# A change to a kernel

A Trainium2 kernel in Tile for eight cores. Each change is traced through the code before it is run; then its result is given, and at the end why.

## The inputs

From the reference program:

~~~python
D_MODEL = 1024
BATCH = 1
SEQ = 512
DEPTH = 1
D_MIX = D_MODEL
D_NSA = D_MIX // 2
D_CONV = D_MIX - D_NSA
HEAD_DIM = 64
N_HEADS = D_NSA // HEAD_DIM
N_KV = 2
REP = N_HEADS // N_KV
KV_W = N_KV * HEAD_DIM
N_GATES = 3 * N_HEADS
D_IN = D_NSA + 6 * KV_W + N_GATES + 3 * D_CONV
L_CMP = 32
S_CMP = 16
L_SLC = 64
N_SEL = 16
WINDOW = 512
Q_BLOCK = 128
CMP_HIDDEN = 256
CONV_W = 3
D_FF = 2816
N_BUCKETS = 32
MAX_DIST = 128
RMS_EPS = 1e-6
NEG = -1e30
FORCE_BONUS = 1e4
kernel_name = "hybrid_nsa_shortconv_convffn_block"
_drawn_inputs = setup_float32
def setup_float32(seed: int = 0) -> dict:
    key = jax.random.key(0)
    ks = jax.random.split(key, 20)
    def nrm(k, shape, scale):
        return jax.random.normal(k, shape, jnp.float32) * scale
    return {
        'x': nrm(ks[0], (BATCH, SEQ, D_MODEL), 1.0),
        'norm_mix_pre': 1.0 + nrm(ks[1], (DEPTH, D_MODEL), 0.05),
        'norm_mix_post': 1.0 + nrm(ks[2], (DEPTH, D_MODEL), 0.05),
        'norm_ffn_pre': 1.0 + nrm(ks[3], (DEPTH, D_MODEL), 0.05),
        'norm_ffn_post': 1.0 + nrm(ks[4], (DEPTH, D_MODEL), 0.05),
        'w_in': nrm(ks[5], (DEPTH, D_MODEL, D_IN), D_MODEL ** -0.5),
        'pe_cmp_k': nrm(ks[6], (DEPTH, L_CMP, HEAD_DIM), 0.5),
        'pe_cmp_v': nrm(ks[7], (DEPTH, L_CMP, HEAD_DIM), 0.5),
        'w_cmp_k1': nrm(ks[8], (DEPTH, L_CMP * HEAD_DIM, CMP_HIDDEN), (L_CMP * HEAD_DIM) ** -0.5),
        'w_cmp_k2': nrm(ks[9], (DEPTH, CMP_HIDDEN, HEAD_DIM), CMP_HIDDEN ** -0.5),
        'w_cmp_v1': nrm(ks[10], (DEPTH, L_CMP * HEAD_DIM, CMP_HIDDEN), (L_CMP * HEAD_DIM) ** -0.5),
        'w_cmp_v2': nrm(ks[11], (DEPTH, CMP_HIDDEN, HEAD_DIM), CMP_HIDDEN ** -0.5),
        'rel_bias': nrm(ks[12], (N_HEADS, N_BUCKETS), 0.5),
        'conv_mix_w': nrm(ks[13], (DEPTH, CONV_W, D_CONV), CONV_W ** -0.5),
        'w_out': nrm(ks[14], (DEPTH, D_MIX, D_MODEL), D_MIX ** -0.5),
        'w_ffn_up': nrm(ks[15], (DEPTH, D_MODEL, 2 * D_FF), D_MODEL ** -0.5),
        'ffn_conv_w': nrm(ks[16], (DEPTH, CONV_W, 2 * D_FF), CONV_W ** -0.5),
        'w_ffn_down': nrm(ks[17], (DEPTH, D_FF, D_MODEL), D_FF ** -0.5),
    }
def setup_float32(seed=0):
    import zlib
    import numpy as np
    out = dict(_drawn_inputs(seed))
    spreads = {}
    factors = {'pe_cmp_k': 3.597}
    for name, (base, spread) in spreads.items():
        noise = np.random.default_rng([zlib.crc32(name.encode()), seed]).standard_normal(out[name].shape)
        drawn = base * np.exp(spread * noise) if base else spread * noise
        out[name] = jnp.asarray(drawn.astype(out[name].dtype))
    for name, factor in factors.items():
        out[name] = (out[name] * factor).astype(out[name].dtype)
    return out
def setup_inputs():
    return {k: jnp.asarray(v).astype(jnp.bfloat16) for k, v in setup_float32(0).items()}
~~~

## The kernel

This version passes the check below. Parts that the changes do not touch are left out, as marked.

~~~python
import math
import ml_dtypes
import numpy as np
from concourse import bass, mybir
from concourse.libnrt import PhysicalAddress
from concourse.replica_groups import logical_to_physical_core_id
BF = mybir.dt.bfloat16
F32 = mybir.dt.float32
ACT = mybir.ActivationFunctionType
ALU = mybir.AluOpType
AX = mybir.AxisListType.X
GROUPS = [list(range(8))]
NEG = -1e30
EPS = 1e-6
NE = 992
NL = 383
D_FF = 2816
QUART = D_FF // 4
NT = 6
def input_shard_spec():
    every = ("core_a", "core_b", "hbm")
    return {
        "rel_bias": (every, None),
        "w_cmp_k1": (None, ("core_b", "hbm"), None),
        "w_cmp_v1": (None, ("core_b", "hbm"), None),
        "pe_cmp_k": (None, ("core_b", "hbm"), None),
        "pe_cmp_v": (None, ("core_b", "hbm"), None),
        "w_ffn_down": (None, ("core_b", "hbm"), None),
        "conv_mix_w": (None, None, every),
    }
def bucket(dist):
    d = np.maximum(dist, 0)
    df = np.maximum(d, 1).astype(np.float64)
    large = 16 + (np.log(df / 16) / math.log(128 / 16) * 16 + 1e-9).astype(np.int64)
    return np.where(d < 16, d, np.minimum(large, 31))
def one_hot_rows():
    dist = np.concatenate([np.arange(NE) - 511, 255 - np.arange(NL)])
    rows = np.zeros((33, NE + NL), np.float32)
    ok = dist >= 0
    rows[bucket(dist), np.arange(dist.size)] = 1.0
    rows[31, :] -= 1.0
    rows[:, ~ok] = 0.0
    rows[32, ~ok] = 1.0
    return rows
def bc(ap, dim, n):
    ap = ap.unsqueeze(dim)
    shape = list(ap.shape)
    shape[dim] = n
    return ap.broadcast_to(shape)
def kernel(tc, ins, outs):
    nc = tc.nc
    V, A, G, T, SP = nc.vector, nc.scalar, nc.gpsimd, nc.tensor, nc.sync
    out = outs[0]
    consts = np.zeros((128, 385), np.float32)
    consts[:, 0:128] = np.eye(128)
    consts[:, 128:256] = (np.arange(128)[:, None] % 32 == np.arange(128)[None, :] % 32) / 1024.0
    consts[:, 257:385] = np.eye(128)[::-1]
    consts[:, 256] = np.arange(128) >= 31
# ... lines 59 to 70 left out
    ):
        def bank(dtype=F32, cols=512, name="bk"):
            return ps.tile([128, cols], dtype, name=name, tag="b", bufs=4)
        def bank_e(dtype=F32, cols=512, name="be"):
            return ps.tile([128, cols], dtype, name=name, tag="e", bufs=4)
        def bank_d(dtype=F32, cols=512, name="bd"):
            return ps.tile([128, cols], dtype, name=name, tag="e", bufs=4)
        x_in = ins["x"]
        xt = [sb.tile([128, 1024], BF, name=f"xt{i}") for i in range(4)]
        cst = sb.tile([128, 385], BF, name="cst")
        ident = cst[:, 0:128]
        flip = cst[:, 257:385]
        flip31 = cst[0:31, 354:385]
        oh = sb.tile([33, NE + NL], BF, name="oh")
        gv = sb.tile([35, 128], BF, name="gv")
        tabc = sb.tile([33, 1], BF, name="tabc")
        pe_sb = sb.tile([8, 128], BF, name="pe_sb")
        mk = sb.tile([128, 16], BF, name="mk")
        G.memset(tabc[:], NEG)
        G.dma_start(tabc[0:32, :], ins["rel_bias"][0, :].rearrange("(p o) -> p o", o=1))
        A.dma_start(gv[0:8, :], ins["norm_mix_pre"][0, :].rearrange("(k p) -> k p", p=128))
        A.preload_act_table_set("natural_log_exp_and_others")
        SP.dma_start(cst[:], c_dram[:])
        for i in range(4):
            SP.dma_start(xt[i][:], x_in[0, 128 * i : 128 * i + 128, :])
        SP.dma_start(oh[:], oh_dram[:])
        pid = nc.partition_id()
        grp = pid // 4
        q4 = pid % 4
        w_in = ins["w_in"]
        wf = sb.tile([128, 8, 4, 128], BF, name="wf")
        wt = sb.tile([128, 8, 141], BF, name="wt")
        V.memset(wt[:, :, 64:65], 0.0)
        w1 = sb.tile([128, 8, 256], BF, name="w1")
        w2 = sb.tile([128, 2, 2, 64], BF, name="w2")
        def cols(c0, n):
            return w_in[0, :, bass.ds(c0, n)].rearrange("(k p) c -> p k c", p=128)
        kvo = grp * 64
        SP.dma_start(wf[:, :, 1, 0:64], cols(kvo + 768, 64))
        SP.dma_start(wf[:, :, 1, 64:128], cols(kvo + 1024, 64))
        SP.dma_start(wf[:, :, 2, 0:64], cols(pid * 64, 64))
        SP.dma_start(wf[:, :, 2, 64:128], cols(pid * 64 + 1304, 64))
        SP.dma_start(wf[:, :, 0, 0:64], cols(kvo + 512, 64))
        SP.dma_start(wf[:, :, 0, 64:128], cols(kvo + 640, 64))
        G.dma_start(pe_sb[:, 0:64], ins["pe_cmp_k"][0, :, :])
        G.dma_start(pe_sb[:, 64:128], ins["pe_cmp_v"][0, :, :])
        G.dma_start(gv[8:16, :], ins["norm_mix_post"][0, :].rearrange("(k p) -> k p", p=128))
        G.dma_start(gv[16:24, :], ins["norm_ffn_pre"][0, :].rearrange("(k p) -> k p", p=128))
        G.dma_start(gv[24:27, 64:128], ins["conv_mix_w"][0, :, :])
        G.dma_start(gv[24:27, 0:64], ins["conv_mix_w"][0, :, :])
        G.dma_start(mk[:], core_dram[bass.ds(pid, 1), :].broadcast_to([128, 16]))
        xo = sb.tile([68, 1024], BF, name="xo")
        gb = sb.tile([128, 256], BF, name="gb")
        wo = sb.tile([128, 8, 1024], BF, name="wo")
        wov = ins["w_out"][0].rearrange("(s r p) c -> s p r c", s=2, p=64)
        fcw = sb.tile([3, 2, QUART], BF, name="fcw")
        wup = sb.tile([128, 8, 2, QUART], BF, name="wup")
        wdn = sb.tile([128, NT, 1024], BF, name="wdn")
        wd = ins["w_ffn_down"][0]
        def behind(one, after):
            tc.add_manual_dep(
                one.ins,
                after.ins.name,
                mybir.DependencyInfo(mybir.DependencyClass.Sync, mybir.DependencyReason.DATA),
                reason="bulk loads give way to exchanges",
            )
        own = grp * 8 + q4
        def cmp_loads(after):
            first = SP.dma_start(w1[0:64], ins["w_cmp_k1"][0].rearrange("(l d) h -> d l h", d=64))
            behind(first, after)
            SP.dma_start(w1[64:128], ins["w_cmp_v1"][0].rearrange("(l d) h -> d l h", d=64))
        def more_loads(after):
            for h, c0 in ((0, 896), (1, 1152)):
                behind(SP.dma_start(wt[:, :, 65 * h : 65 * h + 64], cols(kvo + c0, 64)), after)
            behind(SP.dma_start(wt[:, :, 129:141], cols(grp * 12 + 1280, 12)), after)
            first = SP.dma_start(wf[:, :, 3, 0:64], cols(pid * 64 + 2328, 64))
            behind(first, after)
            SP.dma_start(wf[:, :, 3, 64:128], cols(pid * 64 + 1816, 64))
            SP.dma_start(w2[:, 0], ins["w_cmp_k2"][0].rearrange("(r p) d -> p r d", p=128))
            SP.dma_start(w2[:, 1], ins["w_cmp_v2"][0].rearrange("(r p) d -> p r d", p=128))
            SP.dma_start(xo[2:34, :], x_in[0, bass.ds(own * 32, 32), :])
            SP.dma_start(xo[0:2, :], x_in[0, bass.ds(((own + 15) % 16) * 32 + 30, 2), :])
            SP.dma_start(xo[34:68, :], x_in[0, bass.ds(own * 32 + 126, 34), :])
            bulk = []
            def bulk_dma(dst, src):
                one = SP.dma_start(dst, src)
                if len(bulk) >= 4:
                    behind(one, bulk[-4])
                bulk.append(one)
            for r in range(0, 8, 2):
                for h in range(2):
                    bulk_dma(wo[64 * h : 64 * h + 64, r : r + 2], wov[h][:, r : r + 2])
            for s in range(2):
                SP.dma_start(fcw[:, s], ins["ffn_conv_w"][0, :, bass.ds(q4 * QUART + s * D_FF, QUART)])
            for n in range(3):
                up_load(n, bulk_dma)
        def up_load(n, issue):
            c0, sd, k = 352 * (n // 4), n // 2 % 2, 4 * (n % 2)
            return issue(
                wup[:, k : k + 4, sd, c0 : c0 + 352],
                ins["w_ffn_up"][0, k * 128 : k * 128 + 512, bass.ds(q4 * QUART + (sd * D_FF + c0), 352)].rearrange(
                    "(k p) c -> p k c", p=128
                ),
            )
        gT = sb.tile([128, 28], F32, name="gT")
        onesd = sb.tile([128, 128], BF, name="onesd")
        V.memset(onesd[:], 1.0 / 1024.0)
        wrm = sb.tile([128, 512], BF, name="wrm")
        V.memset(wrm[:], 0.0)
        def warm(n, c=512):
            p_w = bank_d(name="p_w")
            for _ in range(n):
                T.matmul(p_w[:, 0:c], onesd[:], wrm[:, 0:c], start=True, stop=True)
        epst = sb.tile([128, 1], F32, name="epst")
        V.memset(epst[:], EPS)
        one1 = sb.tile([128, 1], F32, name="one1")
        V.memset(one1[:], 1.0)
        tiny = sb.tile([1, 8], F32, name="tiny")
        def rsqrt(dst, ms, scale=1.0):
            A.activation(dst, ms, ACT.Ln, bias=epst[:], scale=scale)
            A.activation(dst, dst, ACT.Exp, scale=-0.5)
        QA = sb.tile([128, 3, 512], BF, name="QA")
        KA = sb.tile([128, 2, 512], BF, name="KA")
        KC = sb.tile([128, 31], BF, name="KC")
        VA = sb.tile([128, 4, 129], BF, name="VA")
        VC = sb.tile([31, 65], BF, name="VC")
        z = sb.tile([128, 516], BF, name="z")
        b_g = sb.tile([128, 514], BF, name="b_g")
        warm(1)
        p_gt = bank_d(BF, 1024, "p_gt")
        T.transpose(p_gt[:, 0:8], gv[0:8, :], cst[0:8, 0:8])
        V.memset(KA[64:128], 0.0)
        V.memset(KA[64:65], 1.0)
        V.memset(KC[64:128], 0.0)
        V.memset(KC[64:65], 1.0)
        V.memset(VC[:, 64:65], 1.0)
        V.memset(z[64:128, 0:4], 0.0)
        V.memset(b_g[64:128, 0:2], 0.0)
        xg = sb.tile([128, 8, 512], BF, name="xg")
        ss = sb.tile([128, 4], F32, name="ss")
        rs = sb.tile([128, 4], F32, name="rs")
        p_xs = {}
        def x_turn(i):
            for hf in range(2):
                p_x = (bank_e if hf else bank)(BF, 1024, "p_x")
                for k in range(4):
                    T.transpose(p_x[:, k * 128 : k * 128 + 128], xt[i][:, (hf * 4 + k) * 128 : (hf * 4 + k) * 128 + 128], ident)
                p_xs[i, hf] = p_x
        def x_square(i):
            junk = wk.tile([128, 1024], BF, name="junk")
            A.activation(junk[:], xt[i][:], ACT.Square, accum_out=ss[:, i : i + 1])
        def x_evac(i, hf):
            if hf and i == 2:
                for k in range(4):
                    A.activation(
                        xg[:, 4 + k, i * 128 : i * 128 + 128], p_xs[i, 1][:, k * 128 : k * 128 + 128], ACT.Copy, scale=gT[:, 4 + k : 5 + k]
                    )
            else:
                V.tensor_tensor(
                    xg[:, hf * 4 : hf * 4 + 4, i * 128 : i * 128 + 128],
                    p_xs[i, hf][:, 0:512].rearrange("p (k t) -> p k t", k=4),
                    bc(gT[:, hf * 4 : hf * 4 + 4], 2, 128),
                    ALU.mult,
                )
        V.tensor_copy(gT[:, 0:8], p_gt[:, 0:8])
        lr_sb = sb.tile([1, NE + NL], BF, name="lr_sb")
        def bias_row(c0, n):
            p_l = bank_d(name="p_l")
            T.matmul(p_l[0:1, 0:n], tabc[:], oh[:, c0 : c0 + n], start=True, stop=True)
            return lambda: A.copy(lr_sb[:, c0 : c0 + n], p_l[0:1, 0:n])
        W = sb.tile([128, 256], BF, name="W")
        WcT = sb.tile([31, 512], BF, name="WcT")
        lap = lr_sb[:]
        pst = lap.ap[0][0]
        for i in range(4):
            if i < 3:
                x_square(i)
            x_turn(i)
            x_evac(i, 0)
            x_evac(i, 1)
        bias_row(NE, NL)()
        G.dma_start(W[:], bass.AP(lap.tensor, lap.offset + NE, [[pst, 1], [1, 128], [1, 256]]))
        x_square(3)
        warm(2)
        def to_quad(cc, pieces):
            for arm in tc.SwitchCoreId([mybir.EngineType.Pool], n=128):
                me = arm.logical % 8
                base = arm.logical - me % 4
                for moves, sem in pieces:
                    sends = []
                    w = 4 // len(moves)
                    for m in range(4):
                        pa = PhysicalAddress.from_phys(logical_to_physical_core_id(base + m), node_id=arm.node_id_4)
                        for j, (src, dst) in enumerate(moves):
                            sends.append(
                                bass.RemoteDMATransfer(
                                    dma_engine_mask=((1 << w) - 1) << (4 * m + w * j),
                                    srcs=[src],
                                    dsts=[bass.Dst(dst(me % 4), rid=pa.rid, pnc=pa.pnc, write_sem=sem.sem)],
                                )
                            )
                    cc.remote_dma_fused(sends)
        mine = bass.ds(q4 * 128, 128)
        ownA = sb.tile([128, 128], BF, name="ownA")
        ownK = sb.tile([128, 128], BF, name="ownK")
        ownV = sb.tile([128, 141], BF, name="ownV")
        allA = sb.tile([128, 4, 128], BF, name="allA")
        allK = sb.tile([128, 4, 128], BF, name="allK")
        allV = sb.tile([128, 4, 141], BF, name="allV")
        rsqrt(rs[:], ss[:], 1.0 / 1024.0)
        dg = sb.tile([128, 4, 128], BF, name="dg")
        G.memset(QA[64:128], 0.0)
        R = sb.tile([128, 512], BF, name="R")
        def project(gi):
            p = bank(name="p_g")
            for k in range(8):
                T.matmul(p[:], wf[:, k, gi, :], xg[:, k, :], start=(k == 0), stop=(k == 7))
            return p
        def own_kv(gi):
            p = bank_e(name="p_kv")
            for k in range(8):
                T.matmul(p[:, 0:128], wf[:, k, gi, :], xg[:, k, mine], start=(k == 0), stop=(k == 7))
            return p
        def share(src, dst, name):
            with tc.collective(replica_groups=GROUPS, shared_outs=[dst[:]], sems=1, stream=name) as cc:
                to_quad(cc, [([(src[:], lambda m: dst[:, m])], cc.sems[0])])
                cc.wait_inc(cc.sems[0], 16, acquire=[dst[:]])
        p = own_kv(1)
        cmp_loads(V.tensor_copy(ownK[:], p[:, 0:128]))
        share(ownK, allK, "kk")
        V.tensor_tensor(dg[:], bc(ident, 1, 4), bc(rs[:], 2, 128), ALU.mult)
        pq = bank(name="p_g")
        for k in range(8):
            if k == 6:
                p_R = bank_d(name="p_R")
                T.matmul(p_R[:], onesd[:], dg[:].rearrange("p i t -> p (i t)"), start=True, stop=True)
                A.activation(R[:], p_R[:], ACT.Copy, scale=1024.0)
            T.matmul(pq[:], wf[:, k, 2, :], xg[:, k, :], start=(k == 0), stop=(k == 7))
        p = own_kv(0)
        more_loads(A.copy(ownA[:], p[:, 0:128]))
        share(ownA, allA, "ka")
        V.scalar_tensor_tensor(QA[0:64, 0, :], pq[0:64, :], 0.125, R[0:64, :], ALU.mult, ALU.mult)
        for c0 in (0, 512):
            bias_row(c0, min(512, NE - c0))()
        G.dma_start(WcT[:], bass.AP(lap.tensor, lap.offset, [[pst, 1], [16, 31], [1, 512]]))
        def own_values():
            p = bank_e(name="p_kv")
            for k in range(8):
                T.matmul(p[:, 0:141], xg[:, k, mine], wt[:, k, :], start=(k == 0), stop=(k == 7))
            A.copy(ownV[:], p[:, 0:141])
        p_pe = bank_d(BF, 1024, "p_pe")
        T.transpose(p_pe[:, 0:8], pe_sb[:], cst[0:8, 0:8])
        peT = sb.tile([128, 8], BF, name="peT")
        A.copy(peT[:], p_pe[:, 0:8])
        p_g2 = bank_d(BF, 1024, "p_g2")
        T.transpose(p_g2[:, 0:27], gv[0:27, :], cst[0:27, 0:27])
        A.copy(gT[:, 8:27], p_g2[:, 8:27])
        gTb = sb.tile([128, 8], BF, name="gTb")
        A.copy(gTb[:], p_g2[:, 16:24])
        g1b = sb.tile([128, 8], BF, name="g1b")
        A.copy(g1b[:], p_g2[:, 8:16])
        g1s = sb.tile([128, 8], F32, name="g1s")
        g1w = sb.tile([128, 8, 128], BF, name="g1w")
        cwd = sb.tile([128, 3, 64], BF, name="cwd")
        mx = sb.tile([128, 4, 3], BF, name="mx")
        p_ss = {}
        def scores(a):
            p_a = {}
            for i in range(4):
                n = 128 * (i + 1)
                if i != 1:
                    p_s = bank(name="p_s")
                o_ap = p_s[:, 128 : 128 + n] if i == 1 else p_s[:, 0:n]
                p_a[i] = o_ap
                T.matmul(o_ap, QA[:, a, i * 128 : i * 128 + 128], KA[:, a, 0:n], start=True, stop=False)
                w0 = 0 if i else 128
                T.matmul(o_ap[:, n - 256 + w0 : n], flip, W[:, w0:256], start=False, stop=True)
            p_ss[a] = p_a
        def smax(a):
            for i in range(4):
                V.reduce_max(mx[:, i, a : a + 1], p_ss[a][i], AX)
        def keys(a):
            lo = slice(64 * a, 64 * a + 64)
            V.tensor_tensor(KA[0:64, a, :], allK[lo].rearrange("p m t -> p (m t)"), R[lo, :], ALU.mult)
        keys(0)
        scores(0)
        A.copy(QA[0:64, 1, :], QA[0:64, 0, :])
        A.copy(b_g[64:128, 2:514], pq[64:128, :])
        keys(1)
        smax(0)
        kvc = sb.tile([128, 520], BF, name="kvc")
        V.tensor_tensor(kvc[:, 0:512], allA[:].rearrange("p m t -> p (m t)"), R[:], ALU.mult)
        kvp = sb.tile([128, 8, 31], BF, name="kvp")
        V.tensor_tensor(
            kvp[:],
            kvc[:, bass.ds(q4 * 8, 496)].rearrange("p (n l) -> p l n", l=16)[:, 0:8, :],
            bc(peT[:], 2, 31),
            ALU.add,
        )
        scores(1)
        xTo = sb.tile([128, 8, 68], BF, name="xTo")
        xg2 = sb.tile([128, 8, 68], BF, name="xg2")
        xg1 = sb.tile([128, 8, 68], BF, name="xg1")
        sqx = sb.tile([128, 8, 68], BF, name="sqx")
        msx = sb.tile([128, 68], F32, name="msx")
        twod = sb.tile([128, 128], BF, name="twod")
        G.memset(twod[:], 2.0 / 1024.0)
        mkf = sb.tile([128, 1], F32, name="mkf")
        def own_rows():
            p_xo = bank_e(BF, 1024, "p_xo")
            for k in range(8):
                T.transpose(p_xo[:, k * 68 : k * 68 + 68], xo[:, k * 128 : k * 128 + 128], cst[0:68, 0:68])
            V.tensor_copy(mkf[:], mk[:, 8:9])
            A.copy(xTo[:], p_xo[:, 0:544].rearrange("p (k t) -> p k t", k=8))
            A.activation(xTo[:, :, 0:2], xTo[:, :, 0:2], ACT.Copy, scale=mkf[:])
            V.tensor_tensor(xg1[:], xTo[:], bc(g1b[:], 2, 68), ALU.mult)
            G.tensor_tensor(xg2[:], xTo[:], bc(gTb[:], 2, 68), ALU.mult)
            A.activation(sqx[:], p_xo[:, 0:544].rearrange("p (k t) -> p k t", k=8), ACT.Square)
        stg = sb.tile([128, 8, 2, 34], BF, name="stg")
        gl = sb.tile([128, 4, 3], F32, name="gl")
        sg = sb.tile([128, 4, 3], F32, name="sg")
        o_sw = [None] * 4
        pts = {}
        def values_in():
            G.tensor_tensor(VA[:], allV[:, :, 0:129], bc(rs[:], 2, 129), ALU.mult)
            G.memset(VA[:, :, 64:65], 1.0)
        def side_work(after):
            for one in [
                G.tensor_tensor(R2[64:128], R[64:128], R[64:128], ALU.mult),
                G.tensor_copy(QA[0:64, 2, :], QA[0:64, 0, :]),
                G.tensor_tensor(b_g[64:128, 2:514], b_g[64:128, 2:514], R[64:128, :], ALU.mult),
            ] + [
                G.tensor_scalar(cwd[64:128, j, :], cst[64:128, 64:128], gT[64:128, 24 + j : 25 + j], None, ALU.mult)
                for j in range(3)
            ]:
                behind(one, after)
        def gain_weights(after):
            behind(G.tensor_tensor(g1s[:], gT[:, 8:16], gT[:, 8:16], ALU.mult), after)
            behind(G.tensor_tensor(g1w[:], bc(onesd[:], 1, 8), bc(g1s[:], 2, 128), ALU.mult), after)
        def gates_exp():
            V.tensor_tensor(gl[:], allV[:, :, bass.ds(q4 * 3 + 129, 3)], bc(rs[:], 2, 3), ALU.mult)
            V.tensor_scalar(gl[:], gl[:], -80.0, None, ALU.max)
            A.activation(sg[:], gl[:], ACT.Exp, scale=-1.0)
        def gates():
            V.tensor_scalar(sg[:], sg[:], 1.0, None, ALU.add)
            V.reciprocal(sg[:], sg[:])
            V.tensor_scalar(sg[:, 0, 0:1], sg[:, 0, 0:1], cst[:, 256:257], None, ALU.mult)
        def maxes(a):
            p_m = bank_e(BF, 1024, name="p_m")
            for i in range(4):
                T.transpose(p_m[64:65, i * 128 : i * 128 + 128], mx[:, i, a : a + 1], ident)
            return A.mul(QA[64:65, a, :], p_m[64:65, 0:512], -1.0)
        def probs(a, *tiles):
            p_t = bank_e(name="p_t")
            pt = wk.tile([128, 512], BF, name="pt", bufs=6)
            c0 = 0
            for i in tiles:
                for jj in range(i + 1):
                    o_ap = p_t[:, c0 : c0 + 128]
                    near = jj >= i - 1
                    T.matmul(o_ap, KA[:, a, jj * 128 : jj * 128 + 128], QA[:, a, i * 128 : i * 128 + 128], start=True, stop=not near)
                    if near:
                        w0 = (jj - i + 1) * 128
                        T.matmul(o_ap, W[:, w0 : w0 + 128], flip, start=False, stop=True)
                    pts[i, a, jj] = pt[:, c0 : c0 + 128]
                    c0 += 128
            return A.activation(pt[:, 0:c0], p_t[:, 0:c0], ACT.Exp)
        p_os = {}
        def values(a, *tiles):
            if a not in p_os:
                p_os[a] = bank(name="p_o")
            for i in tiles:
                for jj in range(i + 1):
                    T.matmul(p_os[a][:, i * 65 : i * 65 + 65], pts[i, a, jj], VA[:, jj, 64 * a : 64 * a + 65], start=(jj == 0), stop=(jj == i))
        ofs = {}
        def gated(a, p_o):
            pv = p_o[:, 0:260].rearrange("p (i d) -> p i d", i=4)
            rc = sb.tile([128, 4], F32, name=f"rc{a}")
            one, v0 = (0, 1) if a == 1 else (64, 0)
            V.reciprocal(rc[:], pv[:, :, one])
            yield
            V.tensor_tensor(rc[:], rc[:], sg[:, :, (a + 1) % 3], ALU.mult)
            yield
            ofs[a] = sb.tile([128, 4, 64], BF, name=f"of{a}")
            V.tensor_tensor(ofs[a][:], pv[:, :, v0 : v0 + 64], bc(rc[:], 2, 64), ALU.mult)
        p_ot = {}
        def mix(a, start, stop):
            for tt in range(2):
                if start:
                    p_ot[tt] = bank(name=f"p_ot{tt}")
                for g in range(2):
                    i = 2 * g + tt
                    o = g * 130
                    if i == 0:
                        if start:
                            T.matmul(p_ot[tt][0:64, 0:2], ofs[a][:, 0, :], wrm[:, 0:2], start=True, stop=False)
                    else:
                        T.matmul(p_ot[tt][0:64, o : o + 2], ofs[a][:, i - 1, :], ident[:, 126:128], start=start and g == 0, stop=False)
                    T.matmul(p_ot[tt][0:64, o + 2 : o + 130], ofs[a][:, i, :], ident, start=False, stop=stop and g == 1)
        he = sb.tile([128, 4, 31], BF, name="he")
        hq = sb.tile([128, 4, 4, 31], BF, name="hq")
        hid = sb.tile([128, 124], F32, name="hid")
        th = sb.tile([128, 124], F32, name="th")
        def cmp_hidden():
            p_hq = bank_e(name="p_hq")
            for m in range(4):
                T.matmul(p_hq[:, 0:124], ident, hq[:, m].rearrange("p a n -> p (a n)"), start=(m == 0), stop=(m == 3))
            A.activation(th[:], p_hq[:, 0:124], ACT.Square, scale=math.sqrt(0.044715))
            A.copy(hid[:], p_hq[:, 0:124])
            V.scalar_tensor_tensor(th[:], th[:], 1.0, hid[:], ALU.add, ALU.mult)
            V.tensor_scalar(th[:], th[:], -48.0, None, ALU.max)
        def cmp_exp():
            A.activation(th[:], th[:], ACT.Exp, scale=-2.0 * math.sqrt(2.0 / math.pi))
        def cmp_sigmoid():
            A.activation(th[:], th[:], ACT.Ln, bias=one1[:])
            A.activation(th[:], th[:], ACT.Exp, scale=-1.0)
        def cmp_gelu():
            V.tensor_tensor(he[:].rearrange("p a n -> p (a n)"), th[:], hid[:], ALU.mult)
        def cmp_kv():
            p_kc = bank_e(name="p_kc")
            for hc in range(2):
                T.matmul(p_kc[0:64, 0:31], w2[:, 0, hc, :], he[:, hc, :], start=(hc == 0), stop=(hc == 1))
            A.copy(KC[0:64, :], p_kc[0:64, 0:31])
            p_vc = bank_e(name="p_vc")
            for hc in range(2):
                T.matmul(p_vc[0:31, 0:64], he[:, 2 + hc, :], w2[:, 1, hc, :], start=(hc == 0), stop=(hc == 1))
            A.copy(VC[:, 0:64], p_vc[0:31, 0:64])
        def cmp_scores():
            p_s = bank(name="p_sc")
            for i in range(4):
                o_ap = p_s[:, i * 31 : i * 31 + 31]
                T.matmul(o_ap, QA[:, 2, i * 128 : i * 128 + 128], KC[:], start=True, stop=False)
                T.matmul(o_ap, WcT[:, i * 128 : i * 128 + 128], flip31, start=False, stop=True)
            ps3 = p_s[:, 0:124].rearrange("p (i n) -> p i n", i=4)
            V.reduce_max(mx[:, :, 2], ps3, AX)
            V.tensor_tensor(ec[:], ps3, bc(mx[:, :, 2], 2, 31), ALU.subtract)
            gates()
            A.activation(ec[:], ec[:], ACT.Exp)
        ec = sb.tile([128, 4, 31], F32, name="ec")
        en = sb.tile([128, 4, 31], BF, name="en")
        pc = sb.tile([31, 512], BF, name="pc")
        rc2 = sb.tile([128, 4], F32, name="rc2")
        def cmp_probs():
# ... lines 514 to 517 left out
            V.reciprocal(rc2[:], rc2[:])
            next(g0, None)
            V.tensor_tensor(rc2[:], rc2[:], sg[:, :, 0], ALU.mult)
            V.tensor_tensor(en[:], ec[:], bc(rc2[:], 2, 31), ALU.mult)
            p_t = bank_e(BF, 1024, "p_tc")
            for i in range(4):
                T.transpose(p_t[0:31, i * 128 : i * 128 + 128], en[:, i, :], ident)
            A.copy(pc[:], p_t[0:31, 0:512])
        def cmp_mix():
            for tt in range(2):
                for g in range(2):
                    i = 2 * g + tt
                    o, t0 = (2, 0) if i == 0 else (130 * g, 128 * i - 2)
                    T.matmul(p_ot[tt][0:64, o : 130 * g + 130], VC[:, 0:64], pc[:, t0 : 128 * i + 128], start=False, stop=(g == 1))
        def windows(ap, g_step):
            st = ap.ap[-1][0]
            return bass.AP(ap.tensor, ap.offset, [list(ap.ap[0]), [g_step * st, 2], [32 * st, 4], [st, 34]])
        ev = sb.tile([128, 8, 68], BF, name="ev")
        def exchange(lo, stream):
            with tc.collective(replica_groups=GROUPS, shared_outs=[ev[lo : lo + 64]], sems=1, stream=stream) as cc:
                (recv,) = cc.sems
                inc = cc.remote_dma_broadcast_einops(
                    ev[lo : lo + 64], stg[lo : lo + 64].rearrange("p s t w -> p s (t w)"), remote_sem=recv, rearrange="R p S f -> S p R f"
                )
                cc.wait_inc(recv, inc, acquire=[ev[lo : lo + 64]])
        p_zs = []
        def conv():
            for tt in range(2):
                p_z = bank_e(name="p_z")
                p_zs.append(p_z)
                for g in range(2):
                    t0 = 256 * g + 128 * tt
                    for j in range(3):
                        T.matmul(
                            p_z[64:128, g * 130 : g * 130 + 130],
                            cwd[64:128, j, :],
                            z[64:128, t0 + j : t0 + j + 130],
                            start=(j == 0),
                            stop=(j == 2),
                        )
        def conv_gate():
            for tt, p_z in enumerate(p_zs):
                V.tensor_tensor(
                    stg[64:128, :, tt, :].rearrange("p (g m) w -> p g m w", g=2),
                    windows(p_z[64:128, :], 130),
                    windows(b_g[64:128, 128 * tt :], 256),
                    ALU.mult,
                )
            exchange(64, "cv")
        fw = sb.tile([128, 2, NT, 4], F32, name="fw")
        def conv_weights():
            p = bank(BF, 1024, "p_fw")
            for s in range(2):
                for c in range(5):
                    o = (s * NT + c) * 4
                    T.transpose(p[:, o : o + 3], fcw[:, s, c * 128 : c * 128 + 128], cst[0:3, 0:3])
                T.transpose(p[64 * s : 64 * s + 64, 20:23], fcw[:, s, 640:704], cst[0:3, 0:3])
            V.tensor_copy(fw[:, 0, 5, 0:3], p[:, 20:23])
            V.tensor_copy(fw[:, :, 0:5, 0:3], p[:, 0 : 8 * NT].rearrange("p (s c t) -> p s c t", s=2, t=4)[:, :, 0:5, 0:3])
        c_g = sb.tile([64, 512], BF, name="c_g")
        R2 = sb.tile([128, 512], BF, name="R2")
        def project3(k0):
            for k in range(k0, k0 + 4):
                T.matmul(px[:], wf[:, k, 3, :], xg[:, k, :], start=(k == 0), stop=(k == 7))
        maxes(0)
        hs = sb.tile([128, 4, 31], BF, name="hs")
        for s in range(2):
            p_h = bank_d(name="p_h")
            for hc in range(2):
                for l in range(8):
                    T.matmul(
                        p_h[:, 31 * hc : 31 * hc + 31],
                        w1[64 * s : 64 * s + 64, l, hc * 128 : hc * 128 + 128],
                        kvp[64 * s : 64 * s + 64, l, :],
                        start=(l == 0),
# ... lines 593 to 643 left out
        for n in range(3, 8):
            behind(up_load(n, SP.dma_start), sent)
        warm(1)
        yg = sb.tile([128, 8, 68], BF, name="yg")
        yg2 = sb.tile([128, 8, 68], BF, name="yg2")
        sq = sb.tile([128, 8, 68], BF, name="sq")
        yx = sb.tile([128, 8, 68], BF, name="yx")
        ry = sb.tile([128, 68], F32, name="ry")
        p_c = bank_d(name="p_c")
        p_ms, p_a, p_b = bank_e(name="p_ms"), bank_e(name="p_a"), bank_e(name="p_b")
        def y_gains(pq, f0, n):
            fs = slice(f0, f0 + n)
            V.tensor_tensor(yg[:, fs], pq, bc(gT[:, 8 + f0 : 8 + f0 + n], 2, 68), ALU.mult)
        def y_gains2(E, f0, n):
            fs = slice(f0, f0 + n)
            E.tensor_tensor(yg2[:, fs], yg[:, fs], bc(gTb[:, fs], 2, 68), ALU.mult)
        def y_sums(p, w, v, *fs):
            for f in fs:
                T.matmul(p[:, 0:68], w[:, f, :] if len(w.shape) == 3 else w[:], v[:, f, :], start=(f == 0), stop=(f == 7))
        def y_matmuls(o_ap, f):
            for r in range(8):
                T.matmul(o_ap, wo[:, r, f * 128 : f * 128 + 128], ev[:, r, :], start=(r == 0), stop=(r == 7))
        for q in range(3):
# ... lines 667 to 679 left out
            if q == 1:
                A.copy(msx[:], p_c[:, 0:68])
        p_m2 = bank_e(name="p_m2")
        p6, p7 = bank(name="p_y6")[:, 0:68], bank(name="p_y7")[:, 0:68]
        y_matmuls(p7, 7)
# ... lines 685 to 699 left out
        ryb = sb.tile([128, 68], BF, name="ryb")
        ry2 = sb.tile([128, 68], F32, name="ry2")
        rya = sb.tile([128, 68], F32, name="rya")
        sy = sb.tile([128, 68], F32, name="sy")
        rb = sb.tile([128, 68], F32, name="rb")
        r2 = sb.tile([128, 68], F32, name="r2")
        r2b = sb.tile([128, 68], BF, name="r2b")
        A.activation(ry[:], p_ms[:, 0:68], ACT.Ln, bias=epst[:])
        A.activation(sy[:], ry[:], ACT.Exp, scale=0.5)
        A.activation(ryb[:], ry[:], ACT.Exp, scale=-0.5)
        A.activation(ry2[:], ry[:], ACT.Exp, scale=-1.0)
        A.activation(rya[:], ry[:], ACT.Exp, scale=-0.5)
        V.tensor_scalar(yg[:, 7], p7, gT[:, 15:16], None, ALU.mult)
        V.tensor_scalar(yg[:, 6], p6, gT[:, 14:15], None, ALU.mult)
        V.scalar_tensor_tensor(r2[:], p_m2[:, 0:68], epst[:], msx[:], ALU.add, ALU.mult)
        y_gains2(V, 6, 2)
        V.tensor_tensor(r2[:], r2[:], p_a[:, 0:68], ALU.add)
        V.tensor_tensor(rb[:], p_b[:, 0:68], sy[:], ALU.mult)
        V.tensor_tensor(r2[:], r2[:], rb[:], ALU.add)
        V.scalar_tensor_tensor(r2[:], r2[:], 0.0, ry2[:], ALU.max, ALU.mult)
        warm(16)
        x2 = sb.tile([128, 8, 68], BF, name="x2")
        x2g = sb.tile([128, 8, 68], BF, name="x2g")
        xa = sb.tile([128, 2, 4, 4, 68], BF, name="xa")
        def x2_parts(E, h):
            hs_ = slice(4 * h, 4 * h + 4)
            E.tensor_tensor(x2g[:, hs_], yg2[:, hs_], bc(ryb[:], 1, 4), ALU.mult)
            E.tensor_tensor(x2g[:, hs_], x2g[:, hs_], xg2[:, hs_], ALU.add)
        x2_parts(G, 1)
        x2_parts(V, 0)
        A.activation(r2[:], r2[:], ACT.Ln, bias=epst[:])
        A.activation(r2b[:], r2[:], ACT.Exp, scale=-0.5)
        A.activation(tiny[:], r2b[0:1, 0:8], ACT.Gelu_apprx_tanh)
        for h in range(2):
            hs_ = slice(4 * h, 4 * h + 4)
            sent = V.tensor_tensor(x2g[:, hs_], x2g[:, hs_], bc(r2b[:], 1, 4), ALU.mult)
        for a in range(6):
            if a < 5:
                behind(SP.dma_start(wdn[:, a], wd[a * 128 : a * 128 + 128, :]), sent)
            else:
                for lo in (64, 0):
                    behind(SP.dma_start(wdn[lo : lo + 64, a], wd[640:704, :]), sent)
        for cq in range(4):
            one = SP.dma_start(gb[32 * cq : 32 * cq + 32, :], ins["norm_ffn_post"][0:1, 256 * cq : 256 * cq + 256].broadcast_to([32, 256]))
            behind(one, sent)
        with tc.collective(replica_groups=GROUPS, shared_outs=[xa[:]], sems=2, stream="quad") as cc:
            to_quad(cc, [([(x2g[:, 4 * h : 4 * h + 4], lambda m, h=h: xa[:, h, m])], cc.sems[h]) for h in range(2)])
# ... lines 747 to 750 left out
        wmix = sb.tile([128, 8, 128], BF, name="wmix")
        one = G.tensor_copy(wmix[:].rearrange("p k (s c) -> p k s c", s=2), wup[:, :, :, 640:704])
        behind(one, sent)
        pairm = sb.tile([128, 128], F32, name="pairm")
        G.tensor_copy(pairm[:], cst[:, 128:256])
        def down(tt, c, parts=(0, 1, 2)):
            for h in parts:
                c0, n = PARTS[tt][h] if h < len(PARTS[tt]) else (0, 0)
                if not n:
                    continue
                if (tt, h) not in p_d:
                    p_d[tt, h] = (bank if h == 2 else bank_e)(name=f"p_d{tt}{h}")
                lo, hi = (0, 128) if c < 5 else ((0, 64) if tt else (64, 128))
                t0 = tt * 128 if c < 4 else 0
                T.matmul(
                    p_d[tt, h][:, 0:n],
                    acts[(c, tt) if c == 4 else c][lo:hi, t0 : t0 + 128],
                    wdn[lo:hi, c, c0 : c0 + n],
                    start=(c == 0),
                    stop=(c == 4),
                )
        PARTS = [[(0, 512), (512, 512)], [(0, 512), (512, 256), (768, 256)]]
        us, ts = {}, {}
        p_us = {}
        def up_part(c, s, ks):
            if (c, s) not in p_us:
                p_us[c, s] = bank(name="p_u")
            pu = p_us[c, s][:, 0:272].rearrange("p (m t) -> p m t", m=4)
            for k in ks:
                lhs = wup[:, k, s, c * 128 : c * 128 + 128] if c < 5 else wmix[:, k, :]
                T.matmul(pu, lhs, xa[:, k // 4, :, k % 4, :], start=(k == 0), stop=(k == 7))
        def up(c, s):
            up_part(c, s, range(4 if (c, s) in p_us else 0, 8))
            u = p_us[c, s][:, 0:272].rearrange("p (m w) -> p m w", w=34)
            if (c, s) == (4, 1):
                us[c, s] = u.rearrange("p (m t) w -> p m t w", t=2)
                ts[c, s] = [sb.tile([128, 4, 32], F32, name=f"t4{tt}") for tt in range(2)]
                for tt in range(2):
                    A.activation(ts[c, s][tt][:], us[c, s][:, :, tt, 2:34], ACT.Copy, scale=fw[:, s, c, 2:3])
                return
            t = wk.tile([128, 8, 32], F32, name="t", bufs=4)
            A.activation(t[:], u[:, :, 2:34], ACT.Copy, scale=fw[:, s, c, 2:3])
            us[c, s], ts[c, s] = u, t
        def taps(c, s):
            u, t = us[c, s], ts[c, s]
            if (c, s) == (4, 1):
                for tt in range(2):
                    th_, uh = t[tt], u[:, :, tt]
                    V.scalar_tensor_tensor(th_[:], uh[:, :, 1:33], fw[:, s, c, 1:2], th_[:], ALU.mult, ALU.add)
                    V.scalar_tensor_tensor(th_[:], uh[:, :, 0:32], fw[:, s, c, 0:1], th_[:], ALU.mult, ALU.add)
                    ac = sb.tile([128, 128], BF, name=f"ac4{tt}")
                    V.tensor_tensor(ac[:].rearrange("p (m w) -> p m w", m=4), ts[c, 0][:, :, tt], th_[:], ALU.mult)
# ... lines 803 to 807 left out
            if s == 0 and c < 5:
                ge = wk.tile([128, 4, 2, 32], F32, name="ge", bufs=2)
# ... lines 810 to 812 left out
            ac = sb.tile([128, 256], BF, name=f"ac{c}")
# ... lines 814 to 816 left out
            else:
                ge = wk.tile([128, 4, 2, 32], F32, name="ge", bufs=2)
# ... lines 819 to 824 left out
        xw = sb.tile([128, 2, 256], BF, name="xw")
        def residual():
            p = bank_e(BF, 1024, "p_xr")
            for tt in range(2):
                for f in range(8):
                    lo = 32 * (f // 2)
                    o = tt * 256 + (f % 2) * 128
                    T.transpose(p[lo : lo + 32, o : o + 128], x2[:, f, tt * 34 + 2 : tt * 34 + 34], ident, tile_position=(0, lo))
            A.copy(xw[:], p[:, 0:512].rearrange("p (t c) -> p t c", t=2))
# ... lines 834 to 862 left out
        for tt in range(2):
            yd = sb.tile([128, 1024], BF, name=f"yd{tt}")
            yds.append(yd)
            rcvs.append(sb.tile([128, 4, 256], BF, name=f"rcv{tt}"))
# ... lines 867 to 899 left out
        for tt in range(2):
# ... lines 901 to 903 left out
            fs = sb.tile([128, 1], F32, name=f"fs{tt}")
            junk2 = wk.tile([128, 256], BF, name="junk2")
            A.activation(junk2[:], p_f[:, 0:256], ACT.Square, accum_out=fs[:])
            yf = wk.tile([128, 256], F32, name="yf")
# ... lines 908 to 910 left out
            fr = sb.tile([128, 1], F32, name=f"fr{tt}")
            rsqrt(fr[:], p_q[:, 0:1])
            fin = sb.tile([128, 256], BF, name=f"fin{tt}")
# ... lines 914 to 946 left out
~~~

## The check

Each version is built for the chip and then run in the instruction-level simulator with its race detector on. The run must end, and the outputs must be finite and agree with the reference within bounds. A version can fail by a data race, a semaphore race, a deadlock, NaN or inf, wrong values, a read of memory that it has not written, or a refusal by the build. The simulator fills memory that was never written with NaN and refuses most reads of bytes that still belong to an earlier tile. Tile gives a tile its slot at its first write; tiles of one tag take their slots in the order in which the code first writes them, while other ready work may be reordered; a deadlock over slots is found when the kernel is built. The race detector takes semaphore waits and drains, with what follows from them, as order. Queue order serves between TensorE's matmuls and transposes, except in the row-tile case below; on another engine it does not order a compute instruction's write after an earlier compute instruction's read, whatever the distance. It also counts as data races, when nothing orders them, two engines on one PSUM bank and 32-partition quadrant, reads included; two matmuls from different row tiles of one tiling mode into one bank and quadrant; and two Pool instructions in which different Q7 cores both read or both write the same 16 partitions, the cores being counted from each operand's start partition. A wait on an engine's compute instruction covers its earlier compute instructions. Most reads of SBUF or PSUM bytes last written under another tensor's name are refused, padding included.

## Change 1, to the kernel above

~~~diff
--- before.py
+++ after.py
@@ -138,7 +138,8 @@
         def cmp_loads(after):
             first = SP.dma_start(w1[0:64], ins["w_cmp_k1"][0].rearrange("(l d) h -> d l h", d=64))
             behind(first, after)
-            SP.dma_start(w1[64:128], ins["w_cmp_v1"][0].rearrange("(l d) h -> d l h", d=64))
+            first = SP.dma_start(w1[64:128], ins["w_cmp_v1"][0].rearrange("(l d) h -> d l h", d=64))
+            behind(first, after)
         def more_loads(after):
             for h, c0 in ((0, 896), (1, 1152)):
                 behind(SP.dma_start(wt[:, :, 65 * h : 65 * h + 64], cols(kvo + c0, 64)), after)
@@ -218,9 +219,12 @@
                 p_xs[i, hf] = p_x
         def x_square(i):
             junk = wk.tile([128, 1024], BF, name="junk")
+            if i == 2:
+                G.tensor_scalar(junk[:], xt[i][:], 2.0, 0.0, ALU.pow, ALU.add, accum_out=ss[:, i : i + 1])
+                return
             A.activation(junk[:], xt[i][:], ACT.Square, accum_out=ss[:, i : i + 1])
         def x_evac(i, hf):
-            if hf and i == 2:
+            if hf and i == 3:
                 for k in range(4):
                     A.activation(
                         xg[:, 4 + k, i * 128 : i * 128 + 128], p_xs[i, 1][:, k * 128 : k * 128 + 128], ACT.Copy, scale=gT[:, 4 + k : 5 + k]
@@ -243,14 +247,12 @@
         lap = lr_sb[:]
         pst = lap.ap[0][0]
         for i in range(4):
-            if i < 3:
-                x_square(i)
+            x_square(i)
             x_turn(i)
             x_evac(i, 0)
             x_evac(i, 1)
         bias_row(NE, NL)()
         G.dma_start(W[:], bass.AP(lap.tensor, lap.offset + NE, [[pst, 1], [1, 128], [1, 256]]))
-        x_square(3)
         warm(2)
         def to_quad(cc, pieces):
             for arm in tc.SwitchCoreId([mybir.EngineType.Pool], n=128):
@@ -359,9 +361,9 @@
         keys(1)
         smax(0)
         kvc = sb.tile([128, 520], BF, name="kvc")
-        V.tensor_tensor(kvc[:, 0:512], allA[:].rearrange("p m t -> p (m t)"), R[:], ALU.mult)
+        G.tensor_tensor(kvc[:, 0:512], allA[:].rearrange("p m t -> p (m t)"), R[:], ALU.mult)
         kvp = sb.tile([128, 8, 31], BF, name="kvp")
-        V.tensor_tensor(
+        G.tensor_tensor(
             kvp[:],
             kvc[:, bass.ds(q4 * 8, 496)].rearrange("p (n l) -> p l n", l=16)[:, 0:8, :],
             bc(peT[:], 2, 31),
@@ -393,15 +395,14 @@
         pts = {}
         def values_in():
             G.tensor_tensor(VA[:], allV[:, :, 0:129], bc(rs[:], 2, 129), ALU.mult)
-            G.memset(VA[:, :, 64:65], 1.0)
+            one = G.memset(VA[:, :, 64:65], 1.0)
+            for j in range(3):
+                behind(G.tensor_scalar(cwd[64:128, j, :], cst[64:128, 64:128], gT[64:128, 24 + j : 25 + j], None, ALU.mult), one)
         def side_work(after):
             for one in [
                 G.tensor_tensor(R2[64:128], R[64:128], R[64:128], ALU.mult),
                 G.tensor_copy(QA[0:64, 2, :], QA[0:64, 0, :]),
                 G.tensor_tensor(b_g[64:128, 2:514], b_g[64:128, 2:514], R[64:128, :], ALU.mult),
-            ] + [
-                G.tensor_scalar(cwd[64:128, j, :], cst[64:128, 64:128], gT[64:128, 24 + j : 25 + j], None, ALU.mult)
-                for j in range(3)
             ]:
                 behind(one, after)
         def gain_weights(after):
~~~

### Trace

1. The hunks, in order.
- `cmp_loads`: the second `w1` load (partitions 64 to 127) also gets `behind(first, after)`.
- `x_square`: for `i == 2`, `G.tensor_scalar` with `ALU.pow`, `ALU.add` and `accum_out=ss[:, 2:3]` replaces the ScalarE square. It touches `junk`, `xt[2]` and `ss`.
- `x_evac`: the ScalarE evacuation moves from tile 2 to tile 3.
- The tile loop: `x_square(3)` moves into the loop, ahead of `x_turn(3)` and the bias row.
- `kvc` and `kvp`: a VectorE product and a VectorE sum move to Pool, reading `allA`, `R`, `kvc` and `peT`.
- `values_in` and `side_work`: the three `cwd` products move behind the `VA` memset.

2. `cmp_loads`. The name `first` is rebound only after its first `behind` has been made. `after` is `V.tensor_copy(ownK[:], p[:, 0:128])`, which depends on `wf`, `xg` and an e-bank. None of these depends on `w1`. A load waiting for that copy therefore forms no cycle, and the destination halves stay disjoint.

3. The square on Pool. The operands are `junk` (bf16 SBUF, [128, 1024]), `xt[2]` (bf16 SBUF, [128, 1024]) and `ss[:, 2:3]` (fp32 SBUF, [128, 1]). None is in PSUM, so Pool's lack of a PSUM port is not touched.
Arithmetic: op0 gives x ** 2.0. A negative base with exponent 2.0 is finite. The accumulator sums 1024 of these along the free dimension.
Scale: `rsqrt(rs[:], ss[:], 1.0 / 1024.0)` expects a sum of squares, which is what column 2 then holds, in fp32.

4. Does Pool accept `accum_out` and `pow`? The Trainium skill describes an accumulator output of `tensor_scalar` for VectorE. It does not say whether Pool has it, nor whether Pool has `pow`. No printed instruction uses either on Pool. The dtypes offer no low-precision reason for refusal, since the accumulator target is fp32. This place stays open as a build risk.

5. `ss` and `junk` over the loop trips.
- i=0 and i=1: ScalarE writes `ss` columns 0 and 1.
- i=2: Pool writes column 2.
- i=3: ScalarE writes column 3.
All four columns are written before `rsqrt` in the code's order, and Tile tracks the writers on both engines. The `junk` tiles are first written in code order 0, 1, 2, 3. Each is dead once written, so slot reuse across ScalarE and Pool is a release that Tile waits for. The depth of `wk` is in left-out lines, but a shallow pool only delays here: no `junk` is held by a later reader.

6. `x_evac`. For i=2, hf=1 now takes the VectorE branch: `p_xs[2, 1][:, 0:512]` as [128, 4, 128] times `gT[:, 4:8]` broadcast, into `xg[:, 4:8, 256:384]`. For i=3, hf=1, ScalarE makes four copies into `xg[:, 4+k, 384:512]`. Every column of `xg` is still written by exactly one evacuation. Each `p_x` has its own bank, and each is read by one engine after its four transposes. The next user of that slot (`p_l` in tag e, for instance) waits for the release. The number and order of bank tiles do not change: two `p_x` per trip, then `p_l`, then `p_w`.

7. Moving `x_square(3)` earlier. It needs only `xt[3]`, loaded by the SP queue independently of ScalarE. On ScalarE it now precedes the four copies of tile 3 and `bias_row(NE, NL)()`. Those copies need `p_x`, which comes from TensorE and the same `xt[3]`. No cycle forms.

8. `kvc` on Pool. Its inputs are `allA` viewed as [128, 512] and `R[:]` as [128, 512], both bf16 SBUF, with output `kvc[:, 0:512]`. `R` is written by ScalarE from `p_R`; `allA` is acquired by `cc.wait_inc`. Both producers precede it in the code, and neither needs `kvc`. Every core issues its `ka` sends before that wait, so a Pool instruction waiting on `allA` cannot hold back a peer's data.

9. `kvp` on Pool. The slice is `bass.ds(q4 * 8, 496)`, then `l` up to 7 and `n` up to 30. The highest offset is 16*30 + 7 = 487. For q4 = 0 the last column is 487; for q4 = 3 it is 24 + 487 = 511. Columns 512 to 519, which nothing in the printed code writes, are never touched. The dynamic offset is now needed on Pool, where `bass.ds(pid, 1)` already serves a Pool DMA.
`peT` is written by `A.copy` earlier. `kvp` reads `kvc` as a RAW dependency, and the skill's GPSIMD page warns that consecutive Pool instructions are no barrier. The order here is a semaphore wait, which Tile draws from the dependency.

10. Does a Pool instruction with another start partition read `R` too? Yes. `side_work` has `G.tensor_tensor(R2[64:128], R[64:128], R[64:128], ALU.mult)` and the `b_g` product. Counted from start partition 64, core 0 reads partitions 64 to 79 of `R`; in `kvc`, core 4 reads them. Two different cores reading the same 16 partitions count as a race unless a wait lies between. Before the change, the printed Pool readers of `R` all started at 64, so this pairing is new.

11. What orders the pair? Read against read of an SBUF tile such as `R` gives no data dependency in Tile. If the queue runs `kvc`, `kvp`, then `side_work`, the wait of `kvp` on `kvc` stands in front of the later instructions in Pool's FIFO, and `kvc` is finished before `R2` starts. If `R2` fell between `kvc` and `kvp`, or before `kvc`, this wait would not order the pair.
`side_work` is called in left-out lines after `maxes(0)`, each product `behind(one, after)`. `kvc` and `kvp` stand well before that in the code, so normal priority favours both among ready instructions. This is likely ordered, but no printed line makes it certain.

12. `cwd` in `values_in`. It reads `cst[64:128, 64:128]` and `gT[64:128, 24:27]`, and writes partitions 64 to 127 from a start of 64. Other printed full-height Pool readers share these partitions, so they too need an order: `pairm` takes `cst[:, 128:256]` and `gain_weights` takes `gT[:, 8:16]`. The `gT` columns come from `A.copy(gT[:, 8:27], ...)`, earlier in the code. The `behind` to the `VA` memset is Pool to Pool, in code order. `conv` reads `cwd`; whether it is called after `values_in` is in left-out lines. `values_in` waits on `allV`, whose sends do not depend on `conv` in what is printed.

13. VectorE loses `kvc` and `kvp`. Their waits on `allA` and `R` move with them. VectorE's later work draws its own waits from its own operands, and the readers of `kvp` (the `p_h` matmuls) now wait on Pool.

14. Weighing. Values, indices, slots and waits close on the printed lines. Two places remain: Pool's acceptance of `pow` with an accumulator, a refusal if it fails and then met first; and the `R` reads from different start partitions, a data race only if nothing orders them. The riskiest new access is `kvc`'s read of `R[64:128]`. The line that closes it for `kvc` is the `kvp` addition, whose wait on `kvc` precedes the later `side_work`. The forecast is a narrow pass.

Verdict before the run: it passes the check (chance of passing: 54 in 100).

### Result

The version was refused by the build.

~~~text
AssertionError: tensor_scalar on nc.gpsimd: op0=pow and op1=add must each be one of bypass, add, subtract, mult, max, min, is_equal, is_gt, is_ge, is_le, is_lt, the Pool engine's TENSOR_SCALAR op set (neuron-cc: NCC_IXCG966 "Instruction engine check failed (Pool)"; a bit-vector op pair is a Vector-engine-only form there, NCC_IBIR766). not_equal and the bit-vector ops run on nc.vector.tensor_scalar; divide, pow, mod and abs_max on neither engine's tensor_scalar
~~~

## Trying a fix

Step 4 found this: `op0=pow` in `x_square(2)` lies outside Pool's TENSOR_SCALAR set, and VectorE's lacks it too. A repair that keeps the square of tile 2 on Pool must still fill `ss[:, 2:3]`; `tensor_tensor` with `mult` plus a VectorE sum needs neither `pow` nor a Pool accumulator.

~~~diff
--- before.py
+++ after.py
@@ -221,5 +221,6 @@
             junk = wk.tile([128, 1024], BF, name="junk")
             if i == 2:
-                G.tensor_scalar(junk[:], xt[i][:], 2.0, 0.0, ALU.pow, ALU.add, accum_out=ss[:, i : i + 1])
+                G.tensor_tensor(junk[:], xt[i][:], xt[i][:], ALU.mult)
+                V.reduce_sum(ss[:, i : i + 1], junk[:], AX)
                 return
             A.activation(junk[:], xt[i][:], ACT.Square, accum_out=ss[:, i : i + 1])
~~~

The product is a Pool form used elsewhere in the kernel, and the sum reaches fp32 `ss` through a tracked read of `junk`. Rounding 1024 squares to bf16 before the sum moves the mean very little. No tile is added. The main risk was hidden by the refusal: `kvc` reads `R` from start partition 0 and `side_work` from 64, ordered if `kvp` stands between them, which is likely. A pass is favoured. Chance of passing: 69 in 100.

The patched version passed the check.

The run confirms that the build takes the new pair and that the check, race detector included, passes; the patched version was not run on a chip. The patch cures the fault and keeps the squaring of tile 2 on Pool. It gives up the single instruction: the sum now runs on VectorE, and the squares are rounded to bf16 in `junk` first. Pool's acceptance of `accum_out` stays untested. The printed lines show no other `pow` to mend.

## Why change 1 failed

An operator of Pool's `tensor_scalar` must belong to the op set that the build checks; the rule comes from the message. Before the change, `x_square` ran on ScalarE with `ACT.Square` for every tile, and the printed Pool `tensor_scalar` calls, those for `cwd`, used only `ALU.mult`. The refusal names the two operators and says nothing of `accum_out`, shape, dtype or memory.

On a chip. The build refuses this version, so no program exists and nothing reaches a chip.

The trace in hindsight. Step 4 found the place but left it undecided: "This place stays open as a build risk." Step 14 then forecast a pass, in effect assuming that an operator used on no printed Pool line would be accepted. The printed code pointed the other way: `pow` appears nowhere else in it, and where Pool squares, in `R2` and `g1s`, it uses `tensor_tensor` with `ALU.mult`. Step 3 checked memory and arithmetic but not whether the operator is legal. A refusal met on every schedule should have outweighed a possible race.

Step 5's remark that no `junk` is held by a later reader no longer holds in the patched version, where VectorE reads the one of tile 2.

Steps 10 and 11 suspected a race on `R` between `kvc` and the product for `R2`. The patched version leaves those lines alone, and the detector reported nothing there; the wait of `kvp` on `kvc`, likely ahead of `side_work` on Pool, is the likely reason. The call of `side_work` is in left-out lines, so the printed code does not settle this order. The highest offsets of step 9 hold.

To carry over. When an instruction moves to Pool, check each ALU operator of its `tensor_scalar` against the engine's permitted set, as well as memory, dtype and shape. An operator that no other line uses on that engine counts as unproven, and multiplication by `tensor_tensor` is the form this kernel already uses for squares on Pool.
